# A change to a kernel

A Trainium2 kernel in raw Bass. Each change is traced through the code before it is run; then its result is given, and at the end why.

## The inputs

From the reference program:

~~~python
D_MODEL = 1024
BATCH = 1
SEQ = 512
DEPTH = 2
CHUNK = 64
HEAD_DIM = 64
A_HEADS = 8
A_LEFT_CHUNKS = 8
A_BAND = (A_LEFT_CHUNKS + 1) * CHUNK
REL_CLIP = 128
A_WIDTH = A_HEADS * HEAD_DIM
B_HEADS = 8
B_KV_HEADS = 2
B_WINDOW = 128
B_LEFT_CHUNKS = B_WINDOW // CHUNK - 1
B_BAND = (B_LEFT_CHUNKS + 1) * CHUNK
B_WIDTH = B_HEADS * HEAD_DIM
B_KV_WIDTH = B_KV_HEADS * HEAD_DIM
N_BRANCHES = 2
IN_COLS = 3 * A_WIDTH + B_WIDTH + 2 * B_KV_WIDTH + N_BRANCHES * D_MODEL
D_FF = 2816
N_EXPERTS = 8
TOP_K = 2
D_FF_EXPERT = 1408
N_DENSE = (DEPTH + 1) // 2
N_MOE = DEPTH // 2
EPS = 1e-6
NEG_INF = -1e30
kernel_name = "hybrid_chunk_relpos_swa_sink_moe"
_drawn_inputs = setup_inputs
def setup_inputs(seed: int = 0) -> dict:
    key = jax.random.key(seed)
    ks = jax.random.split(key, 20)
    def nrm(k, shape, scale):
        return jax.random.normal(k, shape, jnp.float32) * scale
    return {
        "x": nrm(ks[0], (BATCH, SEQ, D_MODEL), 1.0),
        "norm_mix": 1.0 + nrm(ks[1], (DEPTH, D_MODEL), 0.05),
        "w_in": nrm(ks[2], (DEPTH, D_MODEL, IN_COLS), D_MODEL ** -0.5),
        "b_gate": nrm(ks[3], (DEPTH, N_BRANCHES * D_MODEL), 0.1),
        "rel_bias": nrm(ks[4], (DEPTH, A_HEADS, 2 * REL_CLIP + 1), 0.1),
        "sinks": nrm(ks[5], (DEPTH, B_HEADS), 0.5),
        "w_branch_a": nrm(ks[6], (DEPTH, A_WIDTH, D_MODEL), A_WIDTH ** -0.5),
        "w_branch_b": nrm(ks[7], (DEPTH, B_WIDTH, D_MODEL), B_WIDTH ** -0.5),
        "w_out": nrm(ks[8], (DEPTH, D_MODEL, D_MODEL), D_MODEL ** -0.5),
        "norm_ffn": 1.0 + nrm(ks[9], (DEPTH, D_MODEL), 0.05),
        "ffn_w_gate": nrm(ks[10], (N_DENSE, D_MODEL, D_FF), D_MODEL ** -0.5),
        "ffn_w_up": nrm(ks[11], (N_DENSE, D_MODEL, D_FF), D_MODEL ** -0.5),
        "ffn_w_down": nrm(ks[12], (N_DENSE, D_FF, D_MODEL), D_FF ** -0.5),
        "w_router": nrm(ks[13], (N_MOE, D_MODEL, N_EXPERTS), D_MODEL ** -0.5),
        "moe_w_gate": nrm(ks[14], (N_MOE, N_EXPERTS, D_MODEL, D_FF_EXPERT), D_MODEL ** -0.5),
        "moe_w_up": nrm(ks[15], (N_MOE, N_EXPERTS, D_MODEL, D_FF_EXPERT), D_MODEL ** -0.5),
        "moe_w_down": nrm(ks[16], (N_MOE, N_EXPERTS, D_FF_EXPERT, D_MODEL), D_FF_EXPERT ** -0.5),
        "norm_final": 1.0 + nrm(ks[17], (D_MODEL,), 0.05),
    }
def setup_inputs(seed=0):
    import zlib
    import numpy as np
    out = dict(_drawn_inputs(seed))
    spreads = {}
    factors = {'b_gate': 3.989, 'rel_bias': 2.921, 'sinks': 3.804}
    for name, (base, spread) in spreads.items():
        noise = np.random.default_rng([zlib.crc32(name.encode()), seed]).standard_normal(out[name].shape)
        drawn = base * np.exp(spread * noise) if base else spread * noise
        out[name] = __import__('jax').numpy.asarray(drawn.astype(out[name].dtype))
    for name, factor in factors.items():
        out[name] = (out[name] * factor).astype(out[name].dtype)
    return out
~~~

## The kernel

This version passes the check below. Parts that the changes do not touch are left out, as marked.

~~~python
from contextlib import ExitStack
import concourse.bass as bass
from concourse import mybir
F32 = mybir.dt.float32
F32R = mybir.dt.float32r
BF16 = mybir.dt.bfloat16
U32 = mybir.dt.uint32
I32 = mybir.dt.int32
ALU = mybir.AluOpType
ACT = mybir.ActivationFunctionType
AX = mybir.AxisListType
P = 128
D = 1024
T = 512
DEPTH = 2
KD = D // P
TT = T // P
HEADS = 8
HD = 64
D_FF = 2816
# ... lines 21 to 26 stand in the diff
SPL = 2
N_PROJ, N_V, N_GATE, N_BR, N_OUT = 13, 5, 16, 8, 8
U_V = N_PROJ
U_GATE = U_V + N_V
U_BR = U_GATE + N_GATE
U_OUT = U_BR + N_BR
N_MIX = U_OUT + N_OUT
N_GU = 2 * KF
DOWN_TILES = (8, 8, 6)
N_DOWN = 3 * KD
N_FFN = N_GU + N_DOWN
MIX_START = (0, N_MIX + N_FFN)
FFN_START = N_MIX
STEPS = 2 * HEADS * TT
# ... lines 41 to 55 left out
def build_kernel(nc, xT, g_mix, w_in, b_gate, rel_ext, sinks, w_a, w_b, w_out, g_ffn, w_gu, w_down, w_router,
                 moe_gu, moe_down, g_ffn_row, g_final_row, out):
    ctx = ExitStack()
    with ctx:
        def sb(name, shape, dt=F32, where=ctx):
            return where.enter_context(nc.sbuf_tensor(name, shape, dt))
        def sem(name):
            return ctx.enter_context(nc.semaphore(name))
# ... lines 64 to 72 left out
        rinv = sb("rinv", [P, 2 * DEPTH, TT])
        gains = sb("gains", [P, 2 * DEPTH, KD])
# ... lines 75 to 79 left out
        raw = sb("raw", [P, RAW, UNIT], F32, dense)
        w_hi = sb("w_hi", [P, SPL, UNIT], F32R, dense)
        w_lo = sb("w_lo", [P, SPL, UNIT], F32R, dense)
        attn = ExitStack()
# ... lines 84 to 87 left out
        merged = sb("merged", [P, N_GATE, T], F32R, merged_place)
        merged_place.close()
        k_hi = sb("k_hi", [P, HEADS, T], F32R, attn)
        k_lo = sb("k_lo", [P, HEADS, T], F32R, attn)
        kb_hi = sb("kb_hi", [P, 2, T], F32R, attn)
        kb_lo = sb("kb_lo", [P, 2, T], F32R, attn)
        q_both = sb("q_both", [P, 2 * HEADS, T], F32R, attn)
        v_both = sb("v_both", [P, TT, 2 * N_V, P], F32R, attn)
        probs = sb("probs", [P, 2, T], F32, attn)
        pT_hi = sb("pT_hi", [P, PT_BLOCKS, P], F32R, attn)
        pT_lo = sb("pT_lo", [P, PT_BLOCKS, P], F32R, attn)
        bias = norm[:, 0:2 * P]
# ... lines 100 to 106 stand in the diff
        nfar = sb("nfar", [P, DEPTH, HEADS], F32, attn)
        bg = sb("bg", [P, DEPTH, N_GATE], F32, attn)
        stat = sb("stat", [P, 6, 4], F32, attn)
        attn.close()
        ffn = ExitStack()
        a_hi = sb("a_hi", [P, KF, T], F32R, ffn)
        a_lo = sb("a_lo", [P, KF, T], F32R, ffn)
        silu = sb("silu", [P, 2, T], F32, ffn)
        act = sb("act", [P, 2, T], F32, ffn)
        ffn.close()
        routed = ExitStack()
        x_rows = sb("x_rows", [P, TT, D], F32, routed)
# ... lines 119 to 126 left out
        before = sb("before", [P, P], BF16, routed)
# ... lines 128 to 143 left out
        xt_hi = sb("xt_hi", [P, KD, P], F32R, expert)
        xt_lo = sb("xt_lo", [P, KD, P], F32R, expert)
        xt_both = sb("xt_both", [P, KD, P], F32R, expert)
        m_silu = sb("m_silu", [P, SLOTS, T], F32, expert)
        m_act = sb("m_act", [P, SLOTS, T], F32, expert)
        at_hi = sb("at_hi", [P, KFE, P], F32R, expert)
        at_lo = sb("at_lo", [P, KFE, P], F32R, expert)
        at_both = sb("at_both", [P, KFE, P], F32R, expert)
        m_other = sb("m_other", [TAIL, 2, T], F32, expert)
        y_stage = sb("y_stage", [P, SLOTS, D], F32, expert)
        expert.close()
        logits_T = y_stage[:, 0, 0:T]
# ... lines 156 to 161 stand in the diff
        SQ_BANK, IDLE_BANK = 2, 6
        UNIT_BANKS, LOGIT_BANK = (0, 1, 4, 5), 6
        raw_full = [sem(f"raw_full{i}") for i in range(RAW)]
        hi_ready, lo_ready = sem("hi_ready"), sem("lo_ready")
        unit_done = sem("unit_done")
        gains_in, small_in = sem("gains_in"), sem("small_in")
        x_in = [sem(f"x_in{k}") for k in range(KD)]
        basics, consts = sem("basics"), sem("consts")
        const_step = sem("const_step")
        drained_act, drained_dve = sem("drained_act"), sem("drained_dve")
        x_updated, squared, summed = sem("x_updated"), sem("squared"), sem("summed")
        mean_ready, norm_root, rinv_ready, diag_ready, rinv_spread = (sem(n) for n in ("mean_ready", "norm_root", "rinv_ready", "diag_ready", "rinv_spread"))
        rms_ready, h_hi_ready, h_lo_ready = sem("rms_ready"), sem("h_hi_ready"), sem("h_lo_ready")
# ... lines 175 to 181 stand in the diff
        pT_ready, pT_hi_ready, pT_lo_ready, pv_done = sem("pT_ready"), sem("pT_hi_ready"), sem("pT_lo_ready"), sem("pv_done")
        y_moved, y_added, y_hi_ready, y_lo_ready = sem("y_moved"), sem("y_added"), sem("y_hi_ready"), sem("y_lo_ready")
        gated, merged32, merged_hi, merged_lo = sem("gated"), sem("merged32"), sem("merged_hi"), sem("merged_lo")
        silu_ready, act_ready, a_hi_ready, a_lo_ready = sem("silu_ready"), sem("act_ready"), sem("a_hi_ready"), sem("a_lo_ready")
        out_sent = sem("out_sent")
        m_full = [sem(f"m_full{i}") for i in range(M_RAW)]
        m_hi_ready, m_lo_ready, m_done = sem("m_hi_ready"), sem("m_lo_ready"), sem("m_done")
        ident_ready, rows_turned, rows_copied = sem("ident_ready"), sem("rows_turned"), sem("rows_copied")
        logits_ready, logits_turned = sem("logits_ready"), sem("logits_turned")
        gap_ready, gap_exp = sem("gap_ready"), sem("gap_exp")
        route_consts, route_step, picks_ready, ranks_ready = sem("route_consts"), sem("route_step"), sem("picks_ready"), sem("ranks_ready")
        places_ready, lists_summed, lists_ready, counts_ready = sem("places_ready"), sem("lists_summed"), sem("lists_ready"), sem("counts_ready")
        pool_step = sem("pool_step")
        rows_in = sem("rows_in")
        zero_row_sent, h_row_sent = sem("zero_row_sent"), sem("h_row_sent")
        xg_in = [sem("xg_in0"), sem("xg_in1")]
        xt_turned, xt_hi_ready, xt_lo_ready = sem("xt_turned"), sem("xt_hi_ready"), sem("xt_lo_ready")
        m_silu_ready, m_act_ready = sem("m_silu_ready"), sem("m_act_ready")
        at_turned, at_hi_ready, at_lo_ready = sem("at_turned"), sem("at_hi_ready"), sem("at_lo_ready")
        y_copied = sem("y_copied")
        tail_clear, tail_moved, tail_summed, tail_up = sem("tail_clear"), sem("tail_moved"), sem("tail_summed"), sem("tail_up")
# ... lines 203 to 208 stand in the diff
        def expert_units():
            for c, nb in enumerate(CHUNKS):
                for what in ("gate", "up"):
                    for j in range(4):
                        yield what, c, j, 2 * nb * P
            for f in range(KFE):
                yield "down", 0, f, D
        UNITS = list(expert_units())
        assert len(UNITS) == M_UNITS and M_UNITS % M_RAW == 0 and M_UNITS % M_SPL == 0
        CHUNK_END = {c: {w: max(u for u, x in enumerate(UNITS) if x[0] == w and x[1] == c) for w in ("gate", "up")}
                     for c in range(len(CHUNKS))}
        Y_BANKS = (6, 2)
# ... lines 221 to 234 left out
        def step(s):
            hh, qb = s // TT, s % TT
            if hh < HEADS:
                return dict(hh=hh, qb=qb, a=True, rows=HD * (hh % 2), v=hh, keys=(k_hi[:, hh, :], k_lo[:, hh, :]),
                            k0=0, nk=(qb + 1) * P)
            j, g = (hh - HEADS) // 2, hh % 2
            k0 = max(qb - 1, 0) * P
            return dict(hh=hh, qb=qb, a=False, rows=HD * g, v=HEADS + g, head=j + 4 * g, keys=(kb_hi[:, g, :], kb_lo[:, g, :]),
                        k0=k0, nk=(qb + 1) * P - k0)
        def own_blocks(s):
            st = step(s)
            nb, q = st["nk"] // P, s % 2
            if st["qb"] < 2:
                return slice(q, q + 7 * (nb - 1) + 1, 7)
            b = 2 + 2 * (st["k0"] // P - (0 if st["a"] else 1)) + q
# ... lines 250 to 258 left out
        def gain_of(j):
            return j // 2 + DEPTH * (j % 2)
# ... lines 261 to 272 left out
        def halves(u):
            own, other = (slice(0, HD), slice(HD, P)), (slice(HD, P), slice(0, HD))
# ... lines 275 to 283 left out
        def _(sp):
            def load(n, src):
                if n >= RAW:
                    sp.wait_ge(lo_ready, n - RAW + 1)
                sp.dma_start(raw[:, n % RAW, 0:src.shape[1]], src).then_inc(raw_full[n % RAW], 16)
            def expert_unit(e, u):
# ... lines 290 to 292 left out
                sp.dma_start(m_raw[:, u % M_RAW, 0:cols], src[bass.ds(e, 1), row, :, :].rearrange("e p c -> p (e c)")
                             ).then_inc(m_full[u % M_RAW], 16)
            def load_x(k):
                sp.dma_start(xs[:, k, :], xT[:, k, :]).then_inc(x_in[k], 16)
            sp.dma_start(gains[:, 0:DEPTH, :], g_mix).then_inc(gains_in, 16)
            load_x(0)
            load(0, w_in[0, 0])
            load_x(1)
            load(1, w_in[0, 1])
            for k in range(2, KD):
                load_x(k)
            load(2, w_in[0, 2])
            load(3, w_in[0, 3])
            sp.dma_start(bg[:], b_gate).then_inc(small_in, 16)
            for layer in range(DEPTH):
                sp.dma_start(sink[:, layer, :], bass.AP(tensor=sinks.tensor, offset=layer * HEADS, ap=[[0, P], [1, HEADS]])).then_inc(small_in, 16)
                sp.dma_start(far[:, layer, :], bass.AP(tensor=rel_ext.tensor, offset=layer * HEADS * 384,
                                                       ap=[[0, P], [384, HEADS]]), allow_slow_non_contiguous=True).then_inc(small_in, 16)
            for layer in range(DEPTH):
# ... lines 312 to 317 stand in the diff
                    load(n + U_BR + j, (w_a, w_b)[which][layer, i])
                for u in range(N_OUT):
                    load(n + U_OUT + u, w_out[layer, u])
                    if layer == DEPTH - 1 and u >= 3:
                        if u == 3:
                            sp.wait_ge(unit_done, n + U_OUT)
                        for v in FIRST_LOADS[u - 3]:
                            expert_unit(0, v)
                if layer == 0:
                    for u in range(N_GU):
                        load(FFN_START + u, w_gu[u])
                    for u in range(N_DOWN):
# ... lines 330 to 332 left out
            def weights(first, sections):
                with sp.Fori(0, sections) as i:
                    own, following = i % EXPERTS, (i + 1) % EXPERTS
                    for u in range(M_UNITS):
                        sp.wait_ge(m_lo_ready, i * M_UNITS + (first * M_UNITS + u + 1))
                        expert_unit(own if u + M_RAW < M_UNITS else following, u + M_RAW)
            for t in range(TT):
                sp.wait_ge(rows_copied, t + 1)
                sp.dma_start(h_dram[t * P:(t + 1) * P, :], h_rows[:, t, :]).then_inc(h_row_sent, 16)
            for sl in range(SLOTS):
                sp.wait_ge(xg_in[sl], 16)
            weights(0, N_SEC)
            sp.dma_start(gf_row[:], bass.AP(tensor=g_final_row.tensor, offset=0, ap=[[0, P], [1, D]])).then_inc(rows_in, 16)
            sp.wait_ge(counts_ready, 1)
            with sp.If(sp.value_load(most[0:1, 0:1], min_val=0, max_val=T) > CAP):
                weights(N_SEC, MORE_SEC)
            sp.wait_ge(moe_done, 1)
            for t in range(TT):
                sp.dma_start(y_of(t), y_dram[2 * t * P:2 * (t + 1) * P, :].rearrange("(p c) d -> p c d", c=2)
                             ).then_inc(y_back[t], 16)
            for t in range(TT):
                if t < 2:
                    sp.wait_ge(pool_out, t + 1)
                else:
                    sp.wait_ge(dve_out, t - 1)
                sp.dma_start(out[t * P:(t + 1) * P, :], x_rows[:, t, :]).then_inc(out_sent, 16)
            sp.wait_ge(out_sent, 16 * TT)
        @block.gpsimd
        def _(pool):
            pool.memset(idle[:], 0.0)
            pool.memset(eps[:], EPS).then_inc(basics, 1)
            pool.memset(ident[:], 0.0).then_inc(const_step, 1)
            pool.memset(ones[:], 1.0)
            pool.memset(mean_of[:], 1.0 / D).then_inc(basics, 1)
            pool.wait_ge(const_step, 1)
# ... lines 368 to 386 stand in the diff
                    pool.wait_ge(drained_dve, layer * N_PROJ + u + 1)
                    for own, hi, lo, other in halves(u):
                        pool.dma_start(hi[other, :], hi[own, :]).then_inc(k_doubled, 16)
                        pool.dma_start(lo[other, :], lo[own, :]).then_inc(k_doubled, 16)
            def after_step(layer, s):
                pool.wait_ge(probs_ready, layer * STEPS + min(s, STEPS - 1) + 1)
            def gate_lo(layer, g, half):
                n = MIX_START[layer] + U_GATE + g + 2
                c0, c1 = half * UNIT // 2, (half + 1) * UNIT // 2
                hi, lo = split_of(n, c0, c1)
                if half == 0:
                    pool.wait_ge(hi_ready, n + 1)
                    pool.wait_ge(lo_ready, n)
                ins = pool.tensor_tensor(lo, raw[:, n % RAW, c0:c1], hi.bitcast(F32), ALU.subtract)
                if half == 1:
                    ins.then_inc(lo_ready, 1)
# ... lines 403 to 421 stand in the diff
                pool.tensor_copy(bias_t[:, H % 2, T:T + 1], sink[:, layer, head:head + 1]).then_inc(bias_ready, 1)
                pool.wait_ge(bias_ready, H + 1)
            def head_hi(layer, hh):
                H = layer * 2 * HEADS + hh
                r = step(4 * hh)["rows"]
                pool.wait_ge(y_added, H + 1)
                pool.tensor_copy(y_tiles(hh)[0][r:r + HD, :], y_sum[r:r + HD, :]).then_inc(y_hi_ready, 1)
                pool.wait_ge(y_hi_ready, H + 1)
            def head_lo(layer, hh):
                H = layer * 2 * HEADS + hh
                r = step(4 * hh)["rows"]
                y_hi, y_lo = y_tiles(hh)
                pool.tensor_tensor(y_lo[r:r + HD, :], y_sum[r:r + HD, :], y_hi[r:r + HD, :].bitcast(F32),
                                   ALU.subtract).then_inc(y_lo_ready, 1)
                pool.wait_ge(y_lo_ready, H + 1)
            for layer in range(DEPTH):
# ... lines 438 to 465 left out
            pool.wait_ge(bias_masked, DEPTH * HEADS)
# ... lines 467 to 469 left out
            one(pool.affine_select(out=before[:], in_=before[:], compare_op=ALU.is_gt, fill=0.0, base=0,
                                   pattern=[[1, P]], channel_multiplier=-1))
            one(pool.iota(rt[:, 0, :, :], [[0, TT], [-1, EXPERTS]], base=EXPERTS, channel_multiplier=0,
                          allow_small_or_imprecise_dtypes=True))
            one(pool.iota(rt[:, 1, :, :], [[0, TT], [SLOTS, EXPERTS]], base=0, channel_multiplier=0,
                          allow_small_or_imprecise_dtypes=True))
            for c in range(2):
                mine = slice(c * TT, (c + 1) * TT)
                one(pool.iota(entry[:, mine, 0], [[P, TT]], base=-PAD_H, channel_multiplier=1, allow_small_or_imprecise_dtypes=True))
                one(pool.iota(entry[:, mine, 1], [[2 * P, TT]], base=c - PAD_Y, channel_multiplier=2, allow_small_or_imprecise_dtypes=True))
            one(pool.iota(numbers[:], [[1, P]], base=0, channel_multiplier=0, allow_small_or_imprecise_dtypes=True))
# ... lines 481 to 498 left out
            def gather(p, second_round=False):
                for sl in range(SLOTS):
                    def rows_in_slot(n):
                        pool.indirect_dma_start(
                            out=xg[0:n, sl, :], out_offset=None, in_=h_dram,
                            in_offset=bass.IndirectOffsetOnAxis(ap=lists[0:n, SLOTS * p + sl, 0:1], axis=0)).then_inc(xg_in[sl], 16)
# ... lines 505 to 508 left out
            def moves(first, sections):
                for p in range(first, first + sections):
# ... lines 511 to 518 left out
                    for sl in range(SLOTS):
                        pool.wait_ge(y_copied, SLOTS * p + SLOTS + sl + 1)
                        where_used(p, sl, first > 0, lambda n: pool.indirect_dma_start(
                            out=y_dram, out_offset=bass.IndirectOffsetOnAxis(ap=lists[0:n, SLOTS * p + sl, 1:2], axis=0),
# ... lines 523 to 540 left out
        def _(act_):
            A = act_
            def split_hi(n, cols=UNIT):
                A.wait_ge(raw_full[n % RAW], 16 * (n // RAW + 1))
                if n >= SPL:
                    A.wait_ge(unit_done, n - SPL + 1)
                A.activation(split_of(n, 0, cols)[0], raw[:, n % RAW, 0:cols], ACT.Copy).then_inc(hi_ready, 1)
            def square(i, k):
                if i < KD:
                    A.wait_ge(x_in[k], 16)
                else:
                    A.wait_ge(x_updated, i - KD + 1)
                if i >= 2:
                    A.wait_ge(summed, i - 1)
                A.activation(ps[:, SQ_BANK + i % 2, :], xs[:, k, :], ACT.Square).then_inc(squared, 1)
            def warm_root():
                A.activation(warm[:], eps[:], ACT.Sqrt)
# ... lines 558 to 567 stand in the diff
                A.wait_ge(rows_turned, q + 1)
                rows = ps[:, x_bank(q):x_bank(q) + 2, :].rearrange("p b c -> p (b c)")
                if q < TT:
                    A.activation(h_rows[:, t, :], rows, ACT.Copy, scale=rinv[:, 3, t:t + 1]).then_inc(rows_copied, 1)
                else:
                    A.activation(x_rows[:, t, :], rows, ACT.Copy).then_inc(rows_copied, 1)
            def expert_hi(full, u):
                A.wait_ge(m_full[u % M_RAW], full)
                cols = UNITS[u % M_UNITS][3]
                A.activation(m_hi[:, u % M_SPL, 0:cols], m_raw[:, u % M_RAW, 0:cols], ACT.Copy).then_inc(m_hi_ready, 1)
            def h_split_hi(i):
                j, k = i // KD, i % KD
                if j == 0:
# ... lines 581 to 606 left out
            for layer in range(DEPTH):
# ... lines 608 to 625 left out
                        A.activation(hi[own, :], ps[own, unit_bank(u), :], ACT.Copy,
                                     scale=SCALE if 4 <= u < 12 else 1.0).then_inc(kq_hi_ready, 1)
                def v_copy(u):
                    i = layer * N_V + u
                    A.wait_ge(vT_turned, i + 1)
                    A.activation(v_both[:, :, 2 * u:2 * (u + 1), 0:HD],
                                 ps[:, T_BANK + i % 2, :].rearrange("p (t h c) -> p t h c", h=2, c=HD),
                                 ACT.Copy).then_inc(v_hi_ready, 1)
                for u in range(N_V - 1):
                    n = n0 + U_V + u
                    A.wait_ge(unit_done, n + 1)
                    split_hi(n + 2)
# ... lines 638 to 645 stand in the diff
                v_copy(N_V - 1)
                for tick in range(STEPS + 6):
                    if 2 <= tick < STEPS + 2:
# ... lines 649 to 655 stand in the diff
                                     ps[:, T_BANK + s % 2, 0:st["nk"]].rearrange("p (b c) -> p b c", c=P),
                                     ACT.Copy).then_inc(pT_hi_ready, 1)
                    if tick < STEPS:
                        s, st = layer * STEPS + tick, step(tick)
                        A.wait_ge(nmax_ready, s + 1)
                        c = s % 4
                        if st["a"]:
                            A.activation(probs[:, s % 2, 0:st["nk"]], ps[:, S_BANK + s % 2, 0:st["nk"]], ACT.Exp, scale=-1.0,
                                         bias=stat[:, 1, c:c + 1], accum_out=stat[:, 2, c:c + 1]).then_inc(exp_ready, 1)
                        else:
                            A.activation(probs[:, s % 2, 0:st["nk"] + 1], probs[:, s % 2, 0:st["nk"] + 1], ACT.Exp, scale=-1.0,
                                         bias=stat[:, 1, c:c + 1], accum_out=stat[:, 2, c:c + 1]).then_inc(exp_ready, 1)
# ... lines 668 to 672 left out
                    if (tick - 6) in GATES_AT:
                        g = GATES_AT[tick - 6]
                        A.wait_ge(gate_scaled, layer * N_GATE + g + 1)
                        A.activation(gates[:, g, :], gates[:, g, :], ACT.Tanh, scale=0.5,
                                     bias=bg[:, layer, g:g + 1]).then_inc(drained_act, 1)
                    if tick >= 8 and tick % 4 == 0:
                        hh = (tick - 8) // 4
                        H = layer * 2 * HEADS + hh
                        st = step(4 * hh)
                        r = st["rows"]
                        A.wait_ge(pv_done, 2 * (H + 1))
                        A.activation(y_other[r:r + HD, :], ps[HD - r:P - r, O_BANK + hh % 2, :], ACT.Copy).then_inc(y_moved, 1)
                n = n0 + U_BR
                H, r = (layer + 1) * 2 * HEADS - 1, step(4 * (2 * HEADS - 1))["rows"]
                A.wait_ge(y_hi_ready, H)
                A.wait_ge(y_added, H + 1)
                A.activation(y_tiles(2 * HEADS - 1)[0][r:r + HD, :], y_sum[r:r + HD, :], ACT.Copy).then_inc(y_hi_ready, 1)
# ... lines 690 to 698 left out
                for u in range(N_OUT):
# ... lines 700 to 705 left out
                    if layer == DEPTH - 1 and 2 <= u < 2 + M_SPL:
# ... lines 707 to 753 left out
            def passes(first, sections, always_both):
                with nc.Fori(0, sections, engines=[A.engine], head_slot={A.engine: LOOP_SLOT}) as i:
                    def pass_of(slots):
# ... lines 757 to 759 left out
                        for u in range(M_UNITS):
# ... lines 761 to 786 left out
                            if u in TURN_X:
                                turned_x(i * 4 + 4 * (first + 1), TURN_X.index(u))
# ... lines 789 to 799 left out
                    else:
                        with A.If(A.value_load(counts[0:1, bass.ds(i, 1)], min_val=0, max_val=T) > P):
# ... lines 802 to 809 left out
            for t in range(TT):
# ... lines 811 to 813 left out
                A.activation(r1[:, 9, t:t + 1], r1[:, 8, t:t + 1], ACT.Sqrt, scale=1.0 / D, bias=eps[:, 0:1]).then_inc(root_ready, 1)
# ... lines 815 to 818 left out
        def _(V):
            def split_lo(n, cols=UNIT):
                V.wait_ge(hi_ready, n + 1)
                hi, lo = split_of(n, 0, cols)
                V.tensor_tensor(lo, raw[:, n % RAW, 0:cols], hi.bitcast(F32), ALU.subtract).then_inc(lo_ready, 1)
# ... lines 824 to 842 left out
                V.scalar_tensor_tensor(out=h_lo[:, k, :], in0=xs[:, k, :], scalar=gains[:, gain_of(j), k:k + 1],
                                       in1=h_hi[:, k, :].bitcast(F32), op0=ALU.mult, op1=ALU.subtract).then_inc(h_lo_ready, 1)
            def rms(j):
                V.wait_ge(norm_root, j + 1)
                V.reciprocal(rinv[:, j, :], root_[:]).then_inc(rinv_ready, 1)
                if j < 3:
                    V.wait_ge(rinv_ready, j + 1)
                    V.tensor_tensor(norm[:].rearrange("p (t c) -> p t c", c=P), ident[:].unsqueeze(1).to_broadcast([P, TT, P]),
                                    rinv[:, j, :].unsqueeze(2).to_broadcast([P, TT, P]), ALU.mult).then_inc(diag_ready, 1)
            def scaled(out, bank):
                return V.tensor_tensor(out, ps[:, bank, :], rms_inv[:], ALU.mult)
            def small_consts():
# ... lines 855 to 864 stand in the diff
            for k in range(2, KD):
                h_split_lo(k)
            sum_squares(0, 0)
            sum_squares(1, 1)
            split_lo(2)
            for k in range(2, KD):
                sum_squares(k, k)
            split_lo(3)
            for layer in range(DEPTH):
                n0 = MIX_START[layer]
                norm_i = 2 * layer
                rms(norm_i)
# ... lines 877 to 898 left out
                def v_lo(u):
                    i = layer * N_V + u
                    V.wait_ge(v_hi_ready, i + 1)
                    lo_of(v_both[:, :, 2 * u:2 * (u + 1), HD:P],
                          ps[:, T_BANK + i % 2, :].rearrange("p (t h c) -> p t h c", h=2, c=HD),
                          v_both[:, :, 2 * u:2 * (u + 1), 0:HD]).then_inc(v_lo_ready, 1)
                for u in range(N_V):
                    i = layer * N_V + u
# ... lines 907 to 910 left out
                    if u < N_V - 1:
# ... lines 912 to 914 left out
                for tick in range(STEPS + 6):
                    if tick < STEPS:
                        s, st = layer * STEPS + tick, step(tick)
                        c, nk, sc = s % 4, st["nk"], ps[:, S_BANK + s % 2, :]
                        V.wait_ge(scores_ready, s + 1)
                        H = layer * 2 * HEADS + st["hh"]
                        if st["qb"] == 0:
                            V.wait_ge(bias_ready, H + 1)
                        if st["a"]:
                            V.tensor_tensor_reduce(out=sc[:, 0:nk], in0=sc[:, 0:nk], in1=bias_t[:, H % 2, T - nk:T], scale=-1.0,
                                                   scalar=-MASKED, op0=ALU.add, op1=ALU.min,
                                                   accum_out=stat[:, 1, c:c + 1]).then_inc(nmax_ready, 1)
                        else:
# ... lines 928 to 931 left out
                            V.tensor_tensor_reduce(out=probs[:, s % 2, 0:nk + 1], in0=sc[:, 2 * P - nk:2 * P + 1],
                                                   in1=bias_t[:, H % 2, T - nk:T + 1], scale=-1.0, scalar=-MASKED,
                                                   op0=ALU.add, op1=ALU.min, accum_out=stat[:, 1, c:c + 1]).then_inc(nmax_ready, 1)
                    if tick == 1:
                        v_lo(N_V - 1)
                    if 1 <= tick < STEPS + 1:
                        s, st = layer * STEPS + tick - 1, step(tick - 1)
                        c, nk, t = s % 4, st["nk"], probs[:, s % 2, :]
# ... lines 940 to 945 left out
                    if 2 <= tick < STEPS + 2:
                        s, st = layer * STEPS + tick - 2, step(tick - 2)
                        nk = st["nk"]
                        V.wait_ge(pT_hi_ready, s + 1)
                        mine = own_blocks(tick - 2)
                        lo_of(pT_lo[:, mine, :], ps[:, T_BANK + s % 2, 0:nk].rearrange("p (b c) -> p b c", c=P),
# ... lines 952 to 957 left out
                    if tick >= 9 and tick % 4 == 1:
                        hh = (tick - 9) // 4
                        H = layer * 2 * HEADS + hh
                        st = step(4 * hh)
                        r = st["rows"]
                        V.wait_ge(y_moved, H + 1)
                        if hh >= 2:
                            V.wait_ge(y_lo_ready, H - 1)
                        V.tensor_tensor(y_sum[r:r + HD, :], ps[r:r + HD, O_BANK + hh % 2, :], y_other[r:r + HD, :],
                                        ALU.add).then_inc(y_added, 1)
                n = n0 + U_BR
                H, r = (layer + 1) * 2 * HEADS - 1, step(4 * (2 * HEADS - 1))["rows"]
                y_hi, y_lo = y_tiles(2 * HEADS - 1)
                V.wait_ge(y_hi_ready, H + 1)
                V.wait_ge(y_lo_ready, H)
                lo_of(y_lo[r:r + HD, :], y_sum[r:r + HD, :], y_hi[r:r + HD, :]).then_inc(y_lo_ready, 1)
# ... lines 974 to 993 left out
                for j, (which, i) in enumerate(BRANCHES):
# ... lines 995 to 998 left out
                    if i == 0:
                        V.wait_ge(drained_act, N_GATE * (layer + 1))
                        V.wait_ge(y_lo_ready, H + 1)
# ... lines 1002 to 1009 left out
                for u in range(N_OUT):
# ... lines 1011 to 1014 left out
                    V.tensor_tensor(xs[:, u, :], xs[:, u, :], ps[:, T_BANK + n % 2, :], ALU.add).then_inc(x_updated, 1)
                    sum_squares((norm_i + 1) * KD + u, u)
                    h_split_lo((norm_i + 1) * KD + u)
                    if layer == DEPTH - 1 and 2 <= u < 2 + M_SPL:
# ... lines 1019 to 1122 left out
            def passes(first, sections, always_both):
                with nc.Fori(0, sections, engines=[V.engine], head_slot={V.engine: LOOP_SLOT}) as i:
                    def pass_of(slots):
                        moves0 = T_MOVES * first
                        for u in range(M_UNITS):
# ... lines 1128 to 1157 left out
                            if u in TURN_X:
                                turned_x(i * 4 + 4 * (first + 1), TURN_X.index(u))
# ... lines 1160 to 1169 left out
                    else:
                        with V.If(V.value_load(counts[0:1, bass.ds(i, 1)], min_val=0, max_val=T) > P):
# ... lines 1172 to 1194 left out
        def _(E):
            def unit_ready(n):
                E.wait_ge(lo_ready, n + 1)
            def tile_products(n, i, bank, hi, lo, first, final):
                wh, wl = split_of(n, i * P, (i + 1) * P)
                E.matmul(ps[:, bank, :], wh, hi, start=first, stop=False)
                E.matmul(ps[:, bank, :], wh, lo, start=False, stop=False)
                return E.matmul(ps[:, bank, :], wl, hi, start=False, stop=final)
# ... lines 1203 to 1227 left out
            def h_part(n, bank, k, j=None):
                if j is not None:
                    E.wait_ge(h_lo_ready, j * KD + k + 1)
                return tile_products(n, k, bank, h_hi[:, k, :], h_lo[:, k, :], k == 0, k == KD - 1)
            def x_unit(n, bank):
                unit_ready(n)
                for k in range(KD):
                    mm = h_part(n, bank, k)
# ... lines 1236 to 1250 left out
            def turn_v(layer, u):
                i = layer * N_V + u
# ... lines 1253 to 1255 left out
                for t in range(TT):
                    tr = E.transpose(ps[:, T_BANK + i % 2, t * P:(t + 1) * P], probs[:, i % 2, t * P:(t + 1) * P], ident[:])
                tr.then_inc(vT_turned, 1)
            def first_product(u, k):
                (wh, wl), bank = split_of(u, k * P, (k + 1) * P), unit_bank(u)
# ... lines 1261 to 1263 left out
                E.matmul(ps[:, bank, :], wh, h_hi[:, k, :], start=k == 0, stop=False)
                E.wait_ge(h_lo_ready, k + 1)
                E.matmul(ps[:, bank, :], wh, h_lo[:, k, :], start=False, stop=False)
                if k == 0:
                    E.wait_ge(lo_ready, u + 1)
                mm = E.matmul(ps[:, bank, :], wl, h_hi[:, k, :], start=False, stop=k == KD - 1)
# ... lines 1270 to 1273 left out
            for layer in range(DEPTH):
# ... lines 1275 to 1284 left out
                        mm = h_part(n0 + 2, unit_bank(2), k)
                    mm.then_inc(unit_done, 1)
                    unit_ready(n0 + 3)
                    for k in range(KD):
                        if k == 1:
                            spread_rinv(0)
                        mm = h_part(n0 + 3, unit_bank(3), k)
                    mm.then_inc(unit_done, 1)
                else:
                    first_units(n0, norm_i, (unit_bank(0), unit_bank(1)), 2 * KD)
                    x_unit(n0 + 2, unit_bank(2))
                for u in range(3 if layer else 4, N_PROJ):
# ... lines 1297 to 1315 stand in the diff
                E.wait_ge(drained_dve, dve0 + N_PROJ)
                E.wait_ge(k_doubled, 16 * 4 * len(K_UNITS) * (layer + 1))
                def branch_tile(j, which, i, mm_, k):
                    y_hi, y_lo = y_tiles(2 * (4 * which + k))
                    return tile_products(n0 + U_BR + j, 4 * mm_ + k, branch_banks(i)[which] + mm_, y_hi, y_lo, k == 0, k == 3)
                def first_branch(part, half):
                    mm_, k = part // 2, 2 * (part % 2) + half
                    if part == 0 and half == 0:
                        unit_ready(n0 + U_BR)
                        E.wait_ge(y_lo_ready, layer * 2 * HEADS + HEADS)
                    if k == 0:
                        E.wait_ge(nmax_ready, (layer + 1) * STEPS - 1 + mm_)
# ... lines 1328 to 1330 left out
                for tick in range(STEPS + 4):
                    def gate_part(half):
                        g = tick // 4
                        n = n0 + U_GATE + g
                        if tick % 4 == 0 and half == 0:
                            unit_ready(n)
                            if g < 2:
                                E.wait_ge(vT_scaled, layer * N_V + N_V - 1 + g)
                            else:
                                E.wait_ge(gate_scaled, layer * N_GATE + g - 1)
                        k = 2 * (tick % 4) + half
                        mm = tile_products(n, k, n % 2, h_hi[:, k, :], h_lo[:, k, :], k == 0, k == KD - 1)
                        if k == KD - 1:
                            mm.then_inc(unit_done, 1)
                    if 2 <= tick < STEPS + 2:
                        s, st = layer * STEPS + tick - 2, step(tick - 2)
                        E.wait_ge(probs_ready, s + 1)
                        if tick == 2:
# ... lines 1349 to 1356 stand in the diff
                    if tick < STEPS:
                        s, st = layer * STEPS + tick, step(tick)
                        k0, nk, qb = st["k0"], st["nk"], st["qb"]
                        if tick >= 2 and not step(tick - 2)["a"]:
                            E.wait_ge(nmax_ready, s - 1)
                        elif s >= 2:
                            E.wait_ge(exp_ready, s - 1)
                        out = ps[:, S_BANK + s % 2, 0:nk] if st["a"] else ps[:, S_BANK + s % 2, 2 * P - nk:2 * P]
                        q = q_both[:, st["hh"], qb * P:(qb + 1) * P]
                        hi, lo = st["keys"]
                        E.matmul(out, q, hi[:, k0:k0 + nk], start=True, stop=False)
                        E.matmul(out, q, lo[:, k0:k0 + nk], start=False, stop=True).then_inc(scores_ready, 1)
# ... lines 1369 to 1371 left out
                    if 4 <= tick:
# ... lines 1373 to 1381 left out
                        for j, (kt, b, q, nq) in enumerate(products):
                            if (j >= len(products) // 2) == (half == 1):
                                out = ps[:, O_BANK + hh % 2, q * P:(q + nq) * P]
# ... lines 1385 to 1393 left out
                    if tick == 0:
                        turn_v(layer, N_V - 1)
# ... lines 1396 to 1409 left out
                def out_tiles(u, k0, k1):
                    n = n0 + U_OUT + u
                    unit_ready(n)
                    for k in range(k0, k1):
                        if k >= KD - 2 and u == 0:
                            E.wait_ge(merged_lo, layer * KD + k + 1)
                        mm = tile_products(n, k, T_BANK + n % 2, merged[:, 2 * k, :], merged[:, 2 * k + 1, :], k == 0, k == KD - 1)
# ... lines 1417 to 1492 left out
            def passes(first, sections, always_both):
                with E.Fori(0, sections) as i:
                    def pass_of(slots):
# ... lines 1496 to 1515 left out
                        for u, (what, c, j, cols) in enumerate(UNITS):
# ... lines 1517 to 1530 left out
                            else:
# ... lines 1532 to 1548 left out
                                if u in TURN_X:
                                    if u == TURN_X[0]:
                                        E.wait_ge(m_silu_ready, i * 6 + (6 * first + SLOTS + 2 * len(CHUNKS)))
                                    turn_rows(i * 4 + 4 * (first + 1), TURN_X.index(u), i * 16 + 16 * (first + 2))
                    if always_both:
                        pass_of(SLOTS)
                    else:
                        with E.If(E.value_load(counts[0:1, bass.ds(i, 1)], min_val=0, max_val=T) > P):
# ... lines 1557 to 1562 left out
def host_layout(i):
# ... lines 1564 to 1566 left out
    A, Bw = 512, 512
# ... lines 1568 to 1590 left out
    return dict(
        xT=f(x.T.reshape(8, 128, 512).transpose(1, 0, 2)),
        g_mix=f(pk(i["norm_mix"])), w_in=both(lambda w: units(w[:, order], 8, 1), w_in), b_gate=f(bgt),
        rel_ext=f(ext), sinks=f(np.asarray(i["sinks"])),
# ... lines 1595 to 1603 left out
def kernel(**inputs):
# ... lines 1605 to 1610 left out
    ap = {n: nc.dram_tensor(n, a.shape, _mybir.dt.from_np(a.dtype), kind="ExternalInput").ap() for n, a in arrays.items()}
    out = nc.dram_tensor("out", _OUT, F32, kind="ExternalOutput").ap()
# ... lines 1613 to 1616 left out
~~~

## The check

Each version is built for the chip and then run in the instruction-level simulator with its race detector on. The run must end, and the outputs must be finite and agree with the reference within bounds. A version can fail by a data race, a semaphore race, a deadlock, NaN or inf, wrong values, a read of memory that it has not written, or a refusal by the build. The simulator fills memory that was never written with NaN and refuses most reads of bytes that still belong to an earlier tile. The race detector takes semaphore waits and drains, with what follows from them, as order. Queue order serves between TensorE's matmuls and transposes, except in the row-tile case below; on another engine it does not order a compute instruction's write after an earlier compute instruction's read, whatever the distance. It also counts as data races, when nothing orders them, two engines on one PSUM bank and 32-partition quadrant, reads included; two matmuls from different row tiles of one tiling mode into one bank and quadrant; and two Pool instructions in which different Q7 cores both read or both write the same 16 partitions, the cores being counted from each operand's start partition. A wait on an engine's compute instruction covers its earlier compute instructions. Most reads of SBUF or PSUM bytes last written under another tensor's name are refused, padding included.

## Change 1, to the kernel above

~~~diff
--- before.py
+++ after.py
@@ -21,6 +21,7 @@
 KF = D_FF // P
 EPS = 1e-6
 SCALE = HD ** -0.5
+REL = 3 * P
 MASKED = -1e30
 UNIT = 8 * P
 RAW = 4
@@ -100,7 +101,6 @@
         bias_t = sb("bias_t", [P, 2, T + 1], F32, attn)
         y_other = sb("y_other", [P, T], F32, attn)
         y_sum = sb("y_sum", [P, T], F32, attn)
-        flip = sb("flip", [P, P], F32, attn)
         alibi = sb("alibi", [P, 2 * P], F32, attn)
         far = sb("far", [P, DEPTH, HEADS], F32, attn)
         sink = sb("sink", [P, DEPTH, HEADS], F32, attn)
@@ -156,6 +156,7 @@
         def y_of(t):
             return y_in[:, t, :, :] if t < 2 else h_rows[:, 2 * (t - 2):2 * (t - 1), :]
         h_dram = nc.dram_tensor("h_dram", [T + 1, D], F32, kind="Internal").ap()
+        rel_rows = nc.dram_tensor("rel_rows", [DEPTH * HEADS, P, REL], F32, kind="Internal").ap()
         y_dram = nc.dram_tensor("y_dram", [2 * T, D], F32, kind="Internal").ap()
         ps = ctx.enter_context(nc.psum_tensor("ps", [P, 8, T], F32))
         S_BANK, T_BANK, O_BANK, SUM_BANK = 2, 4, 6, 7
@@ -175,7 +176,7 @@
         kq_scaled, kq_hi_ready = sem("kq_scaled"), sem("kq_hi_ready")
         gate_scaled, ffn_scaled, up_scaled = sem("gate_scaled"), sem("ffn_scaled"), sem("up_scaled")
         vT_scaled, vT_turned, v_hi_ready, v_lo_ready = sem("vT_scaled"), sem("vT_turned"), sem("v_hi_ready"), sem("v_lo_ready")
-        bias_in, bias_masked, bias_turned, bias_ready = sem("bias_in"), sem("bias_masked"), sem("bias_turned"), sem("bias_ready")
+        bias_in, bias_masked, bias_ready = sem("bias_in"), sem("bias_masked"), sem("bias_ready")
         k_doubled = sem("k_doubled")
         scores_ready, nmax_ready = sem("scores_ready"), sem("nmax_ready")
         exp_ready, rcp_ready, probs_ready, sink_column = sem("exp_ready"), sem("rcp_ready"), sem("probs_ready"), sem("sink_column")
@@ -203,6 +204,7 @@
         y_sent = [sem("y_sent0"), sem("y_sent1")]
         stage_free = sem("stage_free")
         moe_done = sem("moe_done")
+        rel_copied = sem("rel_copied")
         y_back = [sem(f"y_back{t}") for t in range(TT)]
         mixed, mix_step, sq_ready, root_ready, inv_ready, scaled, pool_out, dve_out = sem("mixed"), sem("mix_step"), sem("sq_ready"), sem("root_ready"), sem("inv_ready"), sem("scaled"), sem("pool_out"), sem("dve_out")
         N_SMALL = 5
@@ -312,6 +314,10 @@
                 n = MIX_START[layer]
                 for u in range(0 if layer else RAW, U_BR):
                     load(n + u, w_in[layer, u])
+                    if layer == 0 and u < RAW + DEPTH * HEADS:
+                        i = u - RAW
+                        sp.dma_start(rel_rows[i], bass.AP(tensor=rel_ext.tensor, offset=i * REL, ap=[[0, P], [1, REL]])
+                                     ).then_inc(rel_copied, 16)
                     if n + u == RAW:
                         sp.dma_start(gains[:, DEPTH:2 * DEPTH, :], g_ffn).then_inc(gains_in, 16)
                 for j, (which, i) in enumerate(BRANCHES):
@@ -368,19 +374,15 @@
             pool.affine_select(out=ident[:], in_=ident[:], compare_op=ALU.not_equal, fill=1.0, base=0,
                                pattern=[[-1, P]], channel_multiplier=1).then_inc(basics, 1)
             pool.memset(bias_t[:, :, 0:2 * P], 0.0)
-            pool.memset(flip[:], 0.0).then_inc(const_step, 1)
-            pool.wait_ge(const_step, 2)
-            pool.affine_select(out=flip[:], in_=flip[:], compare_op=ALU.not_equal, fill=1.0, base=1 - P,
-                               pattern=[[1, P]], channel_multiplier=1).then_inc(consts, 1)
             pool.iota(alibi[:], [[-1, 2 * P]], base=P, channel_multiplier=1,
                       allow_small_or_imprecise_dtypes=True).then_inc(const_step, 1)
+            pool.wait_ge(const_step, 2)
+            pool.memset(alibi[HD:P, 0:2 * HD], -MASKED).then_inc(const_step, 1)
             pool.wait_ge(const_step, 3)
-            pool.memset(alibi[HD:P, 0:2 * HD], -MASKED).then_inc(const_step, 1)
+            pool.memset(alibi[0:HD, 0:HD], -MASKED).then_inc(const_step, 1)
             pool.wait_ge(const_step, 4)
-            pool.memset(alibi[0:HD, 0:HD], -MASKED).then_inc(const_step, 1)
+            pool.memset(alibi[0:HD, 3 * HD:4 * HD], -MASKED).then_inc(const_step, 1)
             pool.wait_ge(const_step, 5)
-            pool.memset(alibi[0:HD, 3 * HD:4 * HD], -MASKED).then_inc(const_step, 1)
-            pool.wait_ge(const_step, 6)
             pool.sem_inc(consts, 1)
             def double_keys(layer):
                 for u in K_UNITS:
@@ -403,19 +405,21 @@
                     pool.wait_ge(lo_ready, n + 1)
             def bias_rows(i):
                 if i % HEADS:
-                    pool.wait_ge(bias_turned, i)
+                    pool.wait_ge(bias_ready, i // HEADS * 2 * HEADS + i % HEADS)
                 else:
                     pool.wait_ge(rinv_spread, 2 * (i // HEADS) + 1)
-                pool.dma_start(bias[:], bass.AP(tensor=rel_ext.tensor, offset=i * 384, ap=[[1, P], [1, 2 * P]])).then_inc(bias_in, 16)
+                pool.wait_ge(rel_copied, 16 * (i + 1))
+                pool.dma_start(bias[:], bass.AP(tensor=rel_rows.tensor, offset=i * P * REL + P - 1, ap=[[REL - 1, P], [1, 2 * P]])
+                               ).then_inc(bias_in, 16)
             def bias_mask(i):
                 pool.wait_ge(bias_in, 16 * (i + 1))
-                pool.memset(bias[HD:P, 3 * HD:4 * HD], MASKED).then_inc(bias_masked, 1)
+                pool.memset(bias[0:HD, 3 * HD:4 * HD], MASKED).then_inc(bias_masked, 1)
                 pool.wait_ge(bias_masked, i + 1)
             def distance_tile(layer, hh):
                 H = layer * 2 * HEADS + hh
                 head = step(TT * hh)["head"]
                 if hh == HEADS:
-                    pool.wait_ge(consts, 4)
+                    pool.wait_ge(consts, 3)
                 pool.wait_ge(nmax_ready, TT * (H - 1))
                 pool.tensor_scalar(bias_t[:, H % 2, 2 * P:T], alibi[:], -2.0 ** -(head + 1), None, ALU.mult)
                 pool.wait_ge(bias_ready, H)
@@ -558,10 +562,10 @@
             def root(j):
                 A.wait_ge(mean_ready, j + 1)
                 A.activation(root_[:], ps[:, SUM_BANK, 0:TT], ACT.Sqrt, bias=eps[:, 0:1]).then_inc(norm_root, 1)
-            def bias_tile(H, bank):
+            def bias_tile(H):
                 layer, hh = H // (2 * HEADS), H % (2 * HEADS)
-                A.wait_ge(bias_turned, layer * HEADS + hh + 1)
-                A.activation(bias_t[:, H % 2, 2 * P:T], ps[:, bank, 2 * P:], ACT.Identity,
+                A.wait_ge(bias_masked, layer * HEADS + hh + 1)
+                A.activation(bias_t[:, H % 2, 2 * P:T], bias, ACT.Identity,
                              bias=nfar[:, layer, hh:hh + 1]).then_inc(bias_ready, 1)
             def rows_copy(q):
                 t = q % TT
@@ -638,8 +642,8 @@
                     if u >= 1:
                         v_copy(u - 1)
                 if layer == 0:
-                    A.wait_ge(consts, 4)
-                bias_tile(layer * 2 * HEADS, O_BANK)
+                    A.wait_ge(consts, 3)
+                bias_tile(layer * 2 * HEADS)
                 A.activation(warm[:], eps[:], ACT.Exp)
                 v_copy(N_V - 2)
                 split_hi(n0 + U_GATE + 1)
@@ -649,7 +653,7 @@
                         s, st = layer * STEPS + tick - 2, step(tick - 2)
                         A.wait_ge(pT_ready, s + 1)
                         if st["qb"] == 0 and st["hh"] < HEADS - 1:
-                            bias_tile(layer * 2 * HEADS + st["hh"] + 1, T_BANK + s % 2)
+                            bias_tile(layer * 2 * HEADS + st["hh"] + 1)
                         if s >= 4:
                             A.wait_ge(pv_done, s // 2 - 1)
                         A.activation(pT_hi[:, own_blocks(tick - 2), :],
@@ -855,10 +859,10 @@
                 V.wait_ge(small_in, 16 * N_SMALL)
                 V.tensor_scalar(bg[:], bg[:], 0.5, None, ALU.mult)
                 V.tensor_scalar(nfar[:], far[:], -1.0, None, ALU.mult).then_inc(consts, 1)
-                V.wait_ge(consts, 3)
+                V.wait_ge(consts, 2)
                 V.scalar_tensor_tensor(out=alibi[:], in0=alibi[:], scalar=-1.0, in1=alibi[:], op0=ALU.mult,
                                        op1=ALU.max).then_inc(consts, 1)
-                V.wait_ge(consts, 4)
+                V.wait_ge(consts, 3)
             for k in range(2):
                 h_split_lo(k)
                 split_lo(k)
@@ -1297,19 +1301,12 @@
                     if u >= 4:
                         E.wait_ge(drained_dve, dve0 + u - 3)
                     x_unit(n0 + u, unit_bank(u))
-                def turn_bias(hh, bank):
-                    i = layer * HEADS + hh
-                    E.wait_ge(bias_masked, i + 1)
-                    E.matmul(ps[:, bank, 2 * P:], flip[:], bias, start=True, stop=True).then_inc(bias_turned, 1)
                 for u in range(N_V):
                     n = n0 + U_V + u
                     if u < 2:
                         E.wait_ge(drained_dve, dve0 + (10, 13)[u])
                     else:
                         E.wait_ge(vT_scaled, layer * N_V + u - 1)
-                    if u == N_V - 1:
-                        E.wait_ge(consts, 4)
-                        turn_bias(0, O_BANK)
                     x_unit(n, unit_bank(U_V + u))
                     if u >= 1:
                         turn_v(layer, u - 1)
@@ -1349,8 +1346,6 @@
                             E.wait_ge(v_lo_ready, (layer + 1) * N_V)
                         if s >= 2:
                             E.wait_ge(pT_lo_ready, s - 1)
-                        if st["qb"] == 0 and st["hh"] < HEADS - 1:
-                            turn_bias(st["hh"] + 1, T_BANK + s % 2)
                         for b in range(st["nk"] // P):
                             tr = E.transpose(ps[:, T_BANK + s % 2, b * P:(b + 1) * P], probs[:, s % 2, b * P:(b + 1) * P], ident[:])
                         tr.then_inc(pT_ready, 1)
~~~

### Trace

1. The diff, hunk by hunk.
 - `REL = 3 * P`, 384.
 - SBUF tensor `flip` removed.
 - Internal DRAM tensor `rel_rows` added, [16, 128, 384] F32.
 - Semaphore `bias_turned` removed, `rel_copied` added.
 - SP: 16 DMAs from `rel_ext` into `rel_rows[i]`, each adding 16 to `rel_copied`.
 - Pool: `flip` construction removed, `const_step` and `consts` renumbered.
 - Pool: `bias_rows` reads `rel_rows` with row step REL-1 and waits on `bias_ready` and `rel_copied`. `bias_mask` masks rows 0:HD. `distance_tile` waits `consts` 3.
 - ScalarE: `bias_tile` reads SBUF `bias` in place of PSUM. Both call sites lose the bank.
 - VectorE: `consts` waits 2 and 3.
 - TensorE: `turn_bias` and its calls go, with the waits on `bias_masked` and `consts`.

2. Are the values the same? Before, bias[p, c] = ext[i*384 + p + c], and the flip matmul gave row p the value ext[i*384 + 127 - p + c]. The new read address is i*P*REL + 127 + 383p + c = i*P*REL + 384p + (127 - p + c). That is row p of copy i, column 127 - p + c. At p=0, c=255 the column is 382; at p=127, c=0 it is 0; both lie inside 0..383. The mask covered rows 64..127 before the flip, so rows 0..63 after it, and `bias[0:HD, 3*HD:4*HD]` matches. Values agree.

3. Are all copies issued? `range(RAW, U_BR)` is 4..33 in layer 0, and `u < RAW + DEPTH * HEADS` admits 4..19, so i = 0..15. Each writes 128 x 384 elements from `[[0, P], [1, REL]]`, a repeated source with distinct destination elements. `rel_rows` is fully written under its own name. The load before copy 7 is `load(11)`, needing `lo_ready` 8, and the one before copy 15 is `load(19)`, needing `lo_ready` 16. The layer 0 rows need only the first eight copies, so no cycle shows here.

4. Do the constants count up? `const_step`: ident memset 1, iota 2, then memsets 3, 4 and 5, each followed by its wait. Those waits order the overlapping alibi writes and cover the earlier `bias_t` memset. `consts`: Pool's `sem_inc` and VectorE's nfar instruction give 2 in either order. `V.wait_ge(consts, 2)` needs both, since VectorE's own third increment comes after it. The alibi fold gives 3, and the waits on 3 need all of them.

5. Is `bias` safe between ScalarE reads and the next DMA? For i=1 the wait is `bias_ready` 1, after tile H=0. For i=7 it is 7, after H=6. For i=9 it is 16 + 1 = 17, after H=16. Each is exactly the completion of the ScalarE instruction that read the previous rows. For i=8 the wait is `rinv_spread` 3, past the norm use of layer 1. VectorE's later `rms` write of `norm` comes after its own `bias_ready` waits, which cover tile H=7. In the other direction, `A.wait_ge(bias_masked, i+1)` covers the memset, which Pool issued after `bias_in` reached 16(i+1). Only one `bias_in` DMA is in flight at a time. These orders hold.

6. Is the overwritten `bias_t` half free? Tile hh+1 is written at step 4hh, after `pT_ready`. That follows `probs_ready` of step 4hh, and so the VectorE reads of head hh-1. The operand is F32 in SBUF and the output is in SBUF, legal for ScalarE. The call places of `bias_rows` and `bias_mask` are left out. On the printed lines ScalarE's tile needs only `bias_masked`, `consts` and `pT_ready`, so no circular wait is visible.

7. What went with `turn_bias`? TensorE wrote O_BANK and T_BANK columns with it, and ScalarE read them there. Both accesses are gone. The dropped `E.wait_ge(consts, 4)` guarded `flip`. The printed transposes use `ident`, which is counted in `basics`, not `consts`.

8. Does `pool.wait_ge(rel_copied, 16 * (i + 1))` prove copy i landed? SP issues copy 0 after `load(4)` and copy 1 after `load(5)`. Between them stands only `sp.wait_ge(lo_ready, 2)`, raised by VectorE's `split_lo(1)`. Nothing on SP waits for `rel_copied`, and `lo_ready` says nothing about copy 0. Both copies may therefore be in flight, and further ones after `load(6)`, `load(7)` and so on.

9. The first trip by hand: Pool reaches `bias_rows(0)`, waits `rinv_spread` 1, then `rel_copied` >= 16. Each copy runs on up to 16 DMA engines. For a [128, 384] shape the outer 128 gives k=16, with each engine posting +1. Copy 0 may have 12 engines done while copy 1 has 4: the sum is 16, and the wait passes with four shares of `rel_rows[0]` not landed. The Trainium skill's page "DMA: Bandwidth & Descriptors" states this case: two DMAs in flight sharing one semaphore let an intermediate wait pass early, and completion is not FIFO per issuing engine.

10. Could another wait order them? `rinv_spread` 1 depends on units and norms, not on `rel_copied`. Copy 1's issue depends on `lo_ready` 2, not on Pool having passed its first wait. So copy 1's increments are unordered with the wait for 16. i=15, with 256 the full total, is unambiguous.

11. Does the printed code elsewhere rest on such a count? `x_in[k]`, `raw_full[n % RAW]` and `y_back[t]` split the semaphores of SP DMAs. `small_in` is waited at its full 16*5 and `out_sent` at its full 16*TT. `rel_copied` is one stream with intermediate targets, and no printed line serialises it.

12. Weighing. Address arithmetic, masking, constants and `bias` reuse close. The open fault is `rel_copied`: different copies' increments can meet the wait for 16 in `bias_rows(0)`, the first place it is used. The consequence is an unordered DRAM read of `rel_rows[0]`, a data race that follows from the ambiguous wait. The semaphore race is met first and exists whatever the timing. In a simulated run the values would probably be right, so the detector is what should object. Forecast: a semaphore race at `pool.wait_ge(rel_copied, ...)`, with a data race on `rel_rows` as the nearest alternative.

Verdict before the run: it fails with a semaphore race (chance of passing: 14 in 100).

### Result

The version failed with a semaphore race.

~~~text
SemaphoreRace: Pool (I-1079) waits for semaphore $217 rel_copied >= 16, which can be met by SP (I-72) (incremented it to 16) and also by SP (I-82) (incremented it to 64): on hardware the wait may pass after either.
~~~

## Trying a fix

Steps 8 to 10 found it: Pool's `rel_copied` >= 16 can be met by I-72, which reaches 16, or by I-82, which reaches 64, since SP sends later copies without waiting. The repair makes each copy's increments follow the earlier ones, which keeps Pool's per-copy targets and the one semaphore.

~~~diff
--- before.py
+++ after.py
@@ -317,4 +317,6 @@
                     if layer == 0 and u < RAW + DEPTH * HEADS:
                         i = u - RAW
+                        if i:
+                            sp.wait_ge(rel_copied, 16 * i)
                         sp.dma_start(rel_rows[i], bass.AP(tensor=rel_ext.tensor, offset=i * REL, ap=[[0, P], [1, REL]])
                                      ).then_inc(rel_copied, 16)
~~~

Copy i is issued only after `rel_copied` reached 16 * i, so its increments follow every one that an earlier Pool target counts, and 16 * (i + 1) proves copies 0 to i landed. The new SP waits depend only on SP's own DMAs, so they add no cycle and no semaphore. The remaining risk lies in left-out lines: the call places of `bias_rows` against its new `bias_ready` wait, and any stale `consts` target. Chance of passing: 85 in 100.

The patched version passed the check.

The run confirms the forecast and shows no second fault in the simulator; the patched version was not run on a chip. The patch cures the fault. "without waiting" is inexact: `load` makes SP wait on `lo_ready`, only not on `rel_copied`. Given up is the overlap among the copies, and a `load` placed after a copy's new wait is also held until the earlier copies have landed. The doubts about left-out lines did not come true.

## Why change 1 failed

The deciding rule is on the Trainium skill's page "DMA: Bandwidth & Descriptors": DMA engines finish independently, and two DMAs in flight that share one semaphore can fill each other's count. An increment that a wait does not count is safe when it is ordered after the wait or after the increments counted. Before the change `bias_rows` read the input `rel_ext` directly, so no copy had to land first.

A chip is exposed too: `bias` could be loaded from rows not yet landed. The page reports stale reads of this kind on trn2, but this kernel was not run there.

The trace in hindsight. The forecast was right, and steps 8 to 10 decided it. Step 6 left the call places of `bias_rows` open, since they are not printed; the patched version keeps them, and its pass settles that doubt for the check. The data race on `rel_rows` that step 12 named as the nearest alternative was not reported; it would follow from the same fault.

To carry over. When a change adds several DMAs that increment one semaphore and a consumer waits at intermediate totals, check that the increments a wait does not count are ordered after that wait or after the increments it counts, for example by issuing each DMA only after the previous one's full count was waited for. Otherwise give each awaited transfer its own semaphore or wait at the full total.
